# A change to a kernel

A Trainium2 kernel in Tile. Each change is traced through the code before it is run; then its result is given, and at the end why.

## The inputs

From the reference program:

~~~python
D_MODEL = 2048
BATCH = 1
SEQ = 256
DEPTH = 2
GRID_W = 64
CTX_LEN = 256
N_MIXERS = 3
EXPAND = 2
D_BRANCH = EXPAND * D_MODEL
FNET_GROUPS = 16
FNET_GROUP_DIM = D_BRANCH // FNET_GROUPS
ATTN_HEAD_DIM = 64
ATTN_Q_HEADS = D_BRANCH // ATTN_HEAD_DIM
ATTN_KV_HEADS = 8
ATTN_GROUP = ATTN_Q_HEADS // ATTN_KV_HEADS
WINDOW = 128
ATTN_BLOCK = 128
ROPE_BASE = 10000.0
GMLP_CHUNK = 128
GMLP_GROUPS = 16
GMLP_GROUP_DIM = D_BRANCH // GMLP_GROUPS
EPS = 1e-6
NEG_INF = -1e30
kernel_name = 'hybrid_fnet_swa_gmlp_prefix_dit'
_drawn_inputs = setup_inputs
def setup_inputs(seed: int = 0) -> dict:
    key = jax.random.key(seed)
    ks = jax.random.split(key, 18)
    n_of = [len(range(m, DEPTH, N_MIXERS)) for m in range(N_MIXERS)]
    kvw2 = 2 * ATTN_KV_HEADS * ATTN_HEAD_DIM
    def nrm(k, shape, s):
        return jax.random.normal(k, shape, jnp.float32) * s
    return {
        'x': nrm(ks[0], (BATCH, SEQ, D_MODEL), 1.0),
        'c': nrm(ks[1], (BATCH, D_MODEL), 1.0),
        'ctx': nrm(ks[2], (BATCH, CTX_LEN, D_MODEL), 1.0),
        'c_ctx': nrm(ks[3], (D_MODEL,), 1.0),
        'norm_g': 1.0 + nrm(ks[4], (DEPTH, D_MODEL), 0.02),
        'ada_w': nrm(ks[5], (DEPTH, D_MODEL, 3 * D_MODEL), 0.5 * D_MODEL ** -0.5),
        'ada_b': nrm(ks[6], (DEPTH, 3 * D_MODEL), 0.02),
        'w_out': nrm(ks[7], (DEPTH, D_BRANCH, D_MODEL), D_BRANCH ** -0.5),
        'fnet_w_in': nrm(ks[8], (n_of[0], D_MODEL, 2 * D_BRANCH), D_MODEL ** -0.5),
        'fnet_w_mix': nrm(ks[9], (n_of[0], FNET_GROUPS, FNET_GROUP_DIM, FNET_GROUP_DIM), FNET_GROUP_DIM ** -0.5),
        'attn_w_in': nrm(ks[10], (n_of[1], D_MODEL, 2 * D_BRANCH + kvw2), D_MODEL ** -0.5),
        'attn_sink': nrm(ks[11], (n_of[1], ATTN_Q_HEADS), 0.5),
        'gmlp_w_in': nrm(ks[12], (n_of[2], D_MODEL, 3 * D_BRANCH), D_MODEL ** -0.5),
        'gmlp_w_s': nrm(ks[13], (n_of[2], GMLP_GROUPS, GMLP_CHUNK, GMLP_CHUNK), GMLP_CHUNK ** -0.5),
        'gmlp_b_s': 1.0 + nrm(ks[14], (n_of[2], GMLP_GROUPS, GMLP_CHUNK), 0.02),
        'gmlp_ln_g': 1.0 + nrm(ks[15], (n_of[2], D_BRANCH), 0.02),
        'gmlp_ln_b': nrm(ks[16], (n_of[2], D_BRANCH), 0.02),
        'final_g': 1.0 + nrm(ks[17], (D_MODEL,), 0.02),
    }
def setup_inputs(seed=0):
    import zlib
    import numpy as np
    out = dict(_drawn_inputs(seed))
    spreads = {}
    factors = {'ctx': 4.084, 'norm_g': 8.0, 'ada_b': 4.499, 'attn_sink': 8.0, 'final_g': 2.823}
    for name, (base, spread) in spreads.items():
        noise = np.random.default_rng([zlib.crc32(name.encode()), seed]).standard_normal(out[name].shape)
        drawn = base * np.exp(spread * noise) if base else spread * noise
        out[name] = __import__('jax').numpy.asarray(drawn.astype(out[name].dtype))
    for name, factor in factors.items():
        out[name] = (out[name] * factor).astype(out[name].dtype)
    return out
~~~

## The kernel

This version passes the check below. Parts that the changes do not touch are left out, as marked.

~~~python
from contextlib import ExitStack, contextmanager, nullcontext
import numpy as np
import concourse.bass as bass
import concourse.tile as tile
from concourse import mybir
from concourse._compat import with_exitstack
from concourse.masks import make_identity
F32 = mybir.dt.float32
F32R = mybir.dt.float32r
F16 = mybir.dt.float16
AF = mybir.ActivationFunctionType
ALU = mybir.AluOpType
AX = mybir.AxisListType
P = 128
D = 2048
KT = D // P
DB = 4096
NB = DB // P
N = 256
# ... lines 20 to 26 left out
def tile_dit(ctx: ExitStack, tc: tile.TileContext, a: dict, out: bass.AP):
    nc = tc.nc
    V, S, PE, GP = nc.vector, nc.scalar, nc.tensor, nc.gpsimd
    const = ctx.enter_context(tc.tile_pool(name="const", bufs=1))
    rawp = ctx.enter_context(tc.tile_pool(name="raw", bufs=3))
    wsp = ctx.enter_context(tc.tile_pool(name="ws", bufs=6))
# ... lines 33 to 38 stand in the diff
        t = rawp.tile([P, D], F32, tag="raw", name="raw")
        n = src.shape[-1]
        last_dma[0] = (q or nc.sync).dma_start(t[:, :n], src).ins
        return t
    last_dma = [None]
    def act(dt=F32):
        return actp.tile([P, 512], dt, tag="act", name="act")
# ... lines 46 to 49 left out
    last_cast, last_sub = [None], [None]
    def split(h, l, src, eng=V):
        last_cast[0] = S.copy(h, src).ins
        last_sub[0] = eng.tensor_tensor(l, src, h.bitcast(F32), op=ALU.subtract).ins
    def half_split(t, i):
        h = wsp.tile([P, 1024], F32R, tag="ws", name="wh")
        l = wsp.tile([P, 1024], F32R, tag="ws", name="wl")
        split(h, l, t[:, i * 1024 : (i + 1) * 1024])
# ... lines 58 to 60 left out
    def squares(t, c):
        for i in range(2):
            junk = actp.tile([P, 1024], BF16, tag="act", name="sq")
# ... lines 64 to 84 left out
        V.tensor_scalar(s.bitcast(I32), s.bitcast(I32), 23, None, op0=ALU.logical_shift_left)
# ... lines 86 to 89 left out
        V.tensor_scalar(x, s.bitcast(I32), n, None, op0=ALU.logical_shift_right)
        return x
    def weight_scale(b, ea):
        x, up, dn = tiny(I32), tiny(), tiny()
        V.tensor_scalar(x, all_sum(b).bitcast(I32), 24, 23, op0=ALU.logical_shift_right, op1=ALU.logical_shift_left)
        V.tensor_scalar(up.bitcast(I32), x, -1.0, 204.0 * 2**23, op0=ALU.mult, op1=ALU.add)
        V.tensor_scalar(dn.bitcast(I32), x, ea, 2.0**23, op0=ALU.add, op1=ALU.max)
        return up, dn
    def col_sum(cols):
        t = tiny()
        V.tensor_reduce(t, cols, axis=AX.X, op=ALU.add)
        return as_b(t)
    def sum_scale(b):
        s, x, up = tiny(), tiny(I32), tiny()
        V.tensor_scalar(s, all_sum(b), 2.0**-70, None, op0=ALU.max)
        V.tensor_scalar(x, s.bitcast(I32), 24, 23, op0=ALU.logical_shift_right, op1=ALU.logical_shift_left)
        V.tensor_scalar(up.bitcast(I32), x, -1.0, 204.0 * 2**23, op0=ALU.mult, op1=ALU.add)
        return x, up
    def split16(t, i, up):
        w = wsp.tile([P, 2, 1024], F16, tag="ws", name="wf")
        src = t[:, i * 1024 : (i + 1) * 1024]
        last_cast[0] = S.activation(w[:, 0], src, AF.Copy, scale=up).ins
        last_sub[0] = V.scalar_tensor_tensor(w[:, 1], src, up, w[:, 0], op0=ALU.mult, op1=ALU.subtract).ins
        return w[:, 0], w[:, 1]
    def ws_split(t):
        return [half_split(t, i) for i in range(2)]
    def mm3(o, wh, wl, xh, xl, start, stop):
        PE.matmul(o, wh, xh, start=start, stop=False)
        PE.matmul(o, wh, xl, start=False, stop=False)
        return PE.matmul(o, wl, xh, start=False, stop=stop).ins
    def rsqrt(pool, src, w, tag, ahead=None, high=None):
# ... lines 121 to 129 left out
        V.tensor_tensor(t, r, r, op=ALU.mult)
# ... lines 131 to 133 left out
        V.scalar_tensor_tensor(r, t, 1.5, r, op0=ALU.add, op1=ALU.mult)
# ... lines 135 to 160 left out
        m = wsp.tile([P, 8, 127], F32, tag="ws", name="wm")
        fold_end[0] = V.tensor_tensor(m, v[:, :, 0, :], v[:, :, 1, :], op=ALU.subtract).ins
        if g < 2:
            t = wsp.tile([P, 8, 127], F32, tag="ws", name="wp")
# ... lines 165 to 173 left out
        l = wfp.tile([P, 8, 127], F32R, tag="wf", name=f"w{nm}l")
        h = wfp.tile([P, 8, 127], F32R, tag="wf", name=f"w{nm}h")
# ... lines 176 to 192 left out
    sx = sta.enter_context(tc.tile_pool(name="sx", reuse_waits="tile", bufs=1))
    with tc.tile_pool(name="st", reuse_waits="tile", bufs=1, side="right") as st:
# ... lines 195 to 202 left out
        sxd = std.enter_context(tc.tile_pool(name="sxd", reuse_waits="tile", bufs=1, side="right"))
# ... lines 204 to 214 left out
        def raw_st(src, until, slots=7, kind=None):
            slot = min([r for r in ring[:slots] if kind in (None, r[0])], key=lambda r: r[1])
# ... lines 217 to 267 left out
                hl = [wsp.tile([P, 1024], F32R, tag="ws", name=n_) for n_ in ("xh", "xl")]
# ... lines 269 to 307 left out
        def u_step(g, nm, k):
# ... lines 309 to 317 left out
            wh, wl = wu[g][k // 8][nm]
# ... lines 319 to 340 left out
        units = {2: (4, 5, 6), 3: (7, 8), 4: (9, 10, 11), 5: (12, 13), 6: (14, 15)}
# ... lines 342 to 391 left out
        wfp = us.enter_context(tc.tile_pool(name="wfp", reuse_waits="tile", bufs=8))
# ... lines 393 to 403 left out
        ua = us.enter_context(tc.tile_pool(name="ua", reuse_waits="tile", bufs=2))
# ... lines 405 to 408 left out
            mt = wsp.tile([P, 2, GD], F32, tag="ws", name="mt")
# ... lines 410 to 435 left out
        wsr = wsp.tile([P, 512], F32, tag="ws", name="wsr")
# ... lines 437 to 449 left out
        spw = wsp.tile([P, 1024], F32R, tag="ws", name="spw")
# ... lines 451 to 484 left out
            l = wsp.tile([P, 8, 127], F32R, tag="ws", name=f"w{nm}l")
            h = wsp.tile([P, 8, 127], F32R, tag="ws", name=f"w{nm}h")
# ... lines 487 to 493 left out
            m = wsp.tile([P, 8, 127], F32, tag="ws", name="wm")
# ... lines 495 to 538 left out
    up = us.enter_context(tc.tile_pool(name="up", reuse_waits="tile", bufs=2))
# ... lines 540 to 553 left out
    def h_scale(b):
        x = exponent(all_sum(b), 23)
        V.tensor_scalar(ea, x, -91.0, 2.0**23, op0=ALU.add, op1=ALU.mult)
        up = up_by(x, 268.0)
        for t in (gs0, sh0):
            V.tensor_scalar(t, t, up, None, op0=ALU.mult)
    for g in range(G):
# ... lines 561 to 617 left out
        def part(xs, ks=range(KT)):
# ... lines 619 to 621 left out
            for k in ks:
                for nm, c0, c1 in xs:
                    wh, wl = w[k // 8][nm]
# ... lines 625 to 652 left out
        def mix(g=g, mh=mh, ml=ml, ph=ph, pl=pl, pqh=pqh, pql=pql, sp=sp):
            for db in range(2):
# ... lines 655 to 665 left out
                ft = up.tile([P, 2, N], F32, tag="ft", name="ft")
# ... lines 667 to 682 left out
    def ada_jobs():
        for pieces in ((0,), (1, 2, 3)):
            for kh in range(2):
# ... lines 686 to 690 left out
                order = [(i, fg) for i in pieces for fg in range(8)]
                if kh == 1 and len(pieces) == 3:
                    thirds = [(3, fg) for fg in range(8)]
                    order = order[:4] + [o for pair in zip(order[4:12], thirds) for o in pair] + order[12:16]
                if True:
                    for i, fg in order:
                        for f in range(2):
                            q = slice(f * 1024, f * 1024 + 1024)
                            if f == 0:
                                wf = adat.tile([P, 1024], F32, tag="zr", name="zr", bufs=2)
                                nc.sync.dma_start(wf, a["adw"][i, kh, fg][:, q])
                            else:
                                wf = wsp.tile([P, 1024], F32, tag="ws", name="wa")
# ... lines 704 to 713 left out
    adat = lay0.enter_context(tc.tile_pool(name="adat", bufs=1))
# ... lines 715 to 720 left out
    ek, upk, dnk, kw = (keepc[:, c : c + 1] for c in range(4))
# ... lines 722 to 751 left out
    def half_scale(sw, sums_):
        x, up = sum_scale(sums_[0])
# ... lines 754 to 762 left out
    with tc.tile_pool(name="yp", reuse_waits="tile", bufs=32) as ypool:
        ys = []
# ... lines 765 to 783 left out
        def y_split0(i):
            for j in range(2):
                k = i % 16 * 2 + j
                if k < 28:
                    if i < 16:
                        t = (ypool if k > 1 else actp).tile([P, 1024], F16, tag="y" if k > 1 else "act", name="y")
                        h, l, up = t[:, 0:512], t[:, 512:1024], ysc[:, 1:2]
# ... lines 791 to 793 left out
                else:
                    h, l, up = act(F32R), act(F32R), osc[i // 16][1]
# ... lines 796 to 798 left out
        if True:
# ... lines 800 to 810 left out
            zt, sc, sb = {}, {}, {4 + i: as_b(nrm[:, 38 + 2 * i : 40 + 2 * i]) for i in range(2)}
# ... lines 812 to 817 left out
            for kg in range(4):
# ... lines 819 to 828 left out
                for j in range(4):
                    k = kg * 4 + j
                    wh, wl = w[j // 2]
# ... lines 832 to 840 left out
            for b in range(4, NB):
# ... lines 842 to 851 left out
                for k in range(KT):
# ... lines 853 to 865 left out
                    wh, wl = w[k // 8]
# ... lines 867 to 906 left out
        def h1_scale():
# ... lines 908 to 912 left out
            up = up_by(x, 268.0)
# ... lines 914 to 920 left out
        for i in range(32):
# ... lines 922 to 952 left out
            with tc.issue_after(last_sub[0]):
                for _ in range(ada_rate.get(i, 1)):
                    next(ada)
            edge = kg in (0, 15)
            for j, b in [(j, b) for b in range(8) for j in range(2)] if edge else [(j, b) for j in range(2) for b in range(8)]:
                q = slice(b * P, (b + 1) * P)
# ... lines 959 to 964 left out
                with tc.issue_after(st_end[0]) if last else nullcontext():
                    e = mm3(o[b], w[j][0][:, q], w[j][1][:, q], *yy[i, j], kg + j == 0, kg * 2 + j == NB - 1)
# ... lines 967 to 970 left out
    x1d = dram.tile([2, P, D], F32, name="x1d")
    gated = dram.tile([1, D], F32, name="gated")
# ... lines 973 to 989 left out
    V.tensor_tensor(r4l, r4, r4h.bitcast(F32), op=ALU.subtract)
# ... lines 991 to 998 left out
        for c, tb in ((0, 0), (0, 1), (1, 0), (1, 1), (2, 0)):
            x1_turn(tb, c)
    r_ps = [psum()[:, 0:N] for _ in range(2)]
# ... lines 1002 to 1007 left out
    l1c = ctx.enter_context(tc.tile_pool(name="l1c", reuse_waits="tile", bufs=1))
# ... lines 1009 to 1014 left out
    def roped(dst, src, tb, pool, tag="rt", eng=V, tab=rope):
        t2 = pool.tile([P, 512], F32, tag=tag, name="rt")
        sv = src.rearrange("p (h d) -> p h d", d=64)
        eng.tensor_tensor(dst.rearrange("p (h d) -> p h d", d=64), sv, tab[:, 0, tb, :].unsqueeze(1).broadcast_to([P, 8, 64]), op=ALU.mult)
        s4 = src.rearrange("p (h a t i) -> p h a t i", a=2, t=2, i=16)
        t4 = t2.rearrange("p (h a t i) -> p h a t i", a=2, t=2, i=16)
        sn = tab[:, 1, tb, :].rearrange("p (a t i) -> p a t i", a=2, t=2)
# ... lines 1022 to 1028 stand in the diff
        ksc = h1p.tile([P, 7], F32, name="ksc", bufs=1)
        kx, ku, hdn = (ksc[:, c : c + 1] for c in (4, 5, 6))
        sqs1 = h1p.tile([P, 8, 2], F32, name="sqs1", bufs=1)
        ident16 = h1p.tile([P, P], F16, name="ident16", bufs=1)
        S.copy(ident16, ident)
        kT = []
        with tc.tile_pool(name="kvp", reuse_waits="tile", bufs=2) as kvp:
            ends = []
            oner = kvp.tile([P, P], F32R, name="oner", bufs=1)
            S.activation(oner, ident, AF.Identity, bias=1.0, scale=0.0)
            for k in range(KT):
                if k % 2 == 0:
                    zx.append(h1p.tile([P, 1024], F16, tag="h1", name="hzx"))
                z2 = zx[k // 2][:, k % 2 * 512 : k % 2 * 512 + 512], kvp.tile([P, 512], F16, tag="hz", name="hz", bufs=16)
                t = kvp.tile([P, 512], F32, tag="ht", name="ht")
                for s in range(2):
                    q = slice(s * N, (s + 1) * N)
                    h, l = (z2[s][:, c : c + N] for c in (0, N))
                    V.scalar_tensor_tensor(t[:, q], x1[k][:, q], gsz[:, k, s : s + 1], r_bc1[:, q] if k else r_ps[s], op0=ALU.mult, op1=ALU.mult)
                    with tc.issue_after(a_end) if (k, s) == (0, 1) else nullcontext():
                        a_ = S.activation(h, t[:, q], AF.Identity, bias=shz[:, k, s : s + 1]).ins
                    with tc.issue_after(e) if (k, s) == (0, 1) else nullcontext():
                        e = V.scalar_tensor_tensor(l, t[:, q], shz[:, k, s : s + 1], h, op0=ALU.add, op1=ALU.subtract).ins
# ... lines 1052 to 1059 left out
                hz.append(z2)
            scn = kvp.tile([P, 27], F32, name="scn", bufs=1)
            def sums2(act_only):
                for n in range(len(pend)):
                    t, c = pend.pop(0)
# ... lines 1065 to 1068 left out
            def loads2(n):
                for j in [next(scans1) for _ in range(n)]:
# ... lines 1071 to 1073 left out
            o = [[psum() for _ in range(2)] for _ in range(4)]
            for kg in range(8):
                with tc.issue_after(ends[max(kg * 2 - 1, 0)][0] if kg else sq_end[0]), tc.issue_after(ends[max(kg * 2 - 1, 0)][1]):
                    if kg:
                        wr = raw(a["wkv"][kg])
                    w = []
                    for i in range(2):
                        w.append(split16(wr, i, upk) if kg or i else w0)
                        with tc.issue_after(last_cast[0]), tc.issue_after(ends[min(kg * 4 + i * 2 + 1, 15)][0]):
# ... lines 1083 to 1086 left out
                if kg == 7:
                    with tc.issue_after(last_sub[0]):
                        V.tensor_scalar(rope, rope, dnk, None, op0=ALU.mult)
                        V.tensor_scalar(hdn, dnk, 0.5, None, op0=ALU.mult)
                for j in range(2):
                    k = kg * 2 + j
                    wh, wl = w[j]
                    for tb in range(4):
                        zt, c = hz[k][tb // 2], tb % 2 * P
                        for kv in range(2):
                            q = slice(kv * 512, (kv + 1) * 512)
                            mm3(o[tb][kv], zt[:, c : c + P], zt[:, N + c : N + c + P], wh[:, q], wl[:, q], k == 0, k == KT - 1)
# ... lines 1099 to 1141 left out
        def layer1_f32(sl):
# ... lines 1143 to 1155 left out
                n = rawp.tile([P, D], F32, tag="raw", name="raw")
# ... lines 1157 to 1162 left out
            def head(h, r, q, kT, v, oo):
                pT = wsp.tile([P, 4, N], F32, tag="ws", name="pT")
                for tb in range(2):
# ... lines 1166 to 1170 left out
                    S.activation(p, o, AF.Exp, bias=m[:, 0:1], scale=-1.0, accum_out=m[:, 1:2])
# ... lines 1172 to 1179 left out
                for kb in range(4):
                    PE.matmul(oo, v[:, kb], pT[:, kb], start=kb == 0, stop=kb == 3)
            for hk in range(8):
                oq = [psum() for _ in range(2)]
                for kg in range(4):
                    w = raw(a["wq"][hk, kg])
                    for k in range(kg * 4, kg * 4 + 4):
                        for tb in range(2):
                            PE.matmul(oq[tb], hT[:, k, tb * P : (tb + 1) * P], w[:, k % 4 * 512 : k % 4 * 512 + 512], start=k == 0, stop=k == KT - 1)
                qT = wsp.tile([P, 4, N], F32, tag="ws", name="qT")
                for tb in range(2):
                    qr = act()
                    roped(qr, oq[tb], tb, actp, "act", tab=tab)
                    o = psum()
                    for j in range(4):
                        PE.transpose(o[:, j * P : (j + 1) * P], qr[:, j * P : (j + 1) * P], ident)
                    S.copy(qT[:, :, tb * P : (tb + 1) * P], o.rearrange("p (j c) -> p j c", j=4))
                two = actp.tile([P, 4, 2, 64], F32, tag="act", name="two")
                for i in range(2):
                    V.tensor_copy(two[:, :, i], kv[0][:, :, hk * 64 : hk * 64 + 64])
# ... lines 1200 to 1204 left out
                for j in range(4):
                    b = hk * 4 + j
                    oo, oz = psum()[:, 0:N], psum()[:, 0:N]
                    for hh in range(2):
                        r = slice(hh * 64, hh * 64 + 64)
                        head(2 * b + hh, r, qT[:, j], kT, kv[1][:, :, hk * 64 : hk * 64 + 64], oo[r])
                    w = raw(a["wz1"][b])
                    for k in range(KT):
                        PE.matmul(oz, w[:, k * P : (k + 1) * P], hT[:, k], start=k == 0, stop=k == KT - 1)
                    t = act()[:, 0:N]
                    S.activation(t, oz, AF.Tanh, scale=0.5)
                    V.scalar_tensor_tensor(t, t, 1.0, oz, op0=ALU.add, op1=ALU.mult)
                    V.scalar_tensor_tensor(yT[:, b], oo, 0.5, t, op0=ALU.mult, op1=ALU.mult)
            row = raw(gated.broadcast_to([P, D]))
            for nm, kn, c0, cn in (("wo1a", 4, 0, 1), ("wo1b", 2, 512, 2), ("wo1c", 4, 1536, 1)):
                o = [[psum() for _ in range(cn)] for _ in range(2)]
                for kg in range(NB // kn):
                    w = wsp.tile([P, 1024], F32, tag="ws", name="w"), wsp.tile([P, 1024], F32, tag="ws", name="w")
# ... lines 1223 to 1229 left out
                for tb in range(2):
                    for c in range(cn):
                        q = slice(c0 + c * 512, c0 + c * 512 + 512)
# ... lines 1233 to 1235 left out
            row = raw(a["fg"].broadcast_to([P, D]))
            for tb in range(2):
                n = rawp.tile([P, D], F32, tag="raw", name="raw")
                S.activation(n, xt[tb], AF.Square, accum_out=s1[:, tb : tb + 1])
                V.scalar_tensor_tensor(xt[tb], xt[tb], rsqrt(sl, s1[:, tb : tb + 1], 1, f"t{tb}"), row, op0=ALU.mult, op1=ALU.mult)
                nc.sync.dma_start(out[tb * P : (tb + 1) * P], xt[tb])
        y1 = []
        raw1, fin = [None], []
# ... lines 1244 to 1250 stand in the diff
                if n % 2 == 0:
# ... lines 1252 to 1264 stand in the diff
            def out_scale():
                V.tensor_reduce(yq[:, 18:19], yq[:, 0:12], axis=AX.X, op=ALU.add)
                o = psum()
                for c, i, st in ((0, 16, True), (0, 17, False), (1, 18, True)):
                    PE.matmul(o[:, c : c + 1], ones.broadcast_to([P, P]), yq[:, i : i + 1], start=st, stop=i > 16)
                V.tensor_scalar(yq[:, 28:30], o[:, 0:2], 2.0**-70, None, op0=ALU.max)
                V.tensor_scalar(yq[:, 20:22].bitcast(I32), yq[:, 28:30].bitcast(I32), 24, 23, op0=ALU.logical_shift_right, op1=ALU.logical_shift_left)
                V.tensor_scalar(yq[:, 22:24].bitcast(I32), yq[:, 20:22].bitcast(I32), -1.0, 204.0 * 2**23, op0=ALU.mult, op1=ALU.add)
                V.tensor_tensor(ub, uw, uy, op=ALU.mult)
# ... lines 1274 to 1280 stand in the diff
                    yf[j * 2 + i] = t[:, i * N : i * N + N], t[:, 512 + i * N : 512 + i * N + N]
            def y_parts(k):
                return yf[k] if k < 24 else (yh[k][:, 0:N], yh[k][:, N : 2 * N])
            def w_scaled(t, i):
                h, l = (wsp.tile([P, 1024], F32R, tag="ws", name=n_) for n_ in ("wh", "wl"))
                src = t[:, i * 1024 : (i + 1) * 1024]
                last_cast[0] = S.activation(h, src, AF.Copy, scale=ub).ins
                last_sub[0] = V.scalar_tensor_tensor(l, src, ub, h.bitcast(F32), op0=ALU.mult, op1=ALU.subtract).ins
                return h, l
            def o1_step(k, os_, wh, wl):
                while len(yh) <= min(k + 4, NB - 1) and (len(yh) < 28 or fin):
                    y_split(len(yh))
# ... lines 1293 to 1299 stand in the diff
                    PE.transpose(o[:, tb * P : (tb + 1) * P], kr[tb][:, hp * P : (hp + 1) * P], ident)
                t = act()
                S.activation(t, o, AF.Copy, scale=ku)
                kT.append(t)
            def d_turn(half):
# ... lines 1305 to 1307 left out
                V.tensor_scalar(dsc[:, half * 4 : half * 4 + 4], o[:, 0::P], dnk, dnk, op0=ALU.mult, op1=ALU.mult)
            def prep_kk(hk):
                kkh = at.tile([P, 512], F16, tag="kkh", name="kkh")
                kkl = at.tile([P, 512], F16, tag="kkl", name="kkl")
                b = (hk % 2) * 64
                src = kT[hk // 2][b : b + 64, :]
                for c in (0, 64):
                    S.copy(kkh[c : c + 64, :], src)
# ... lines 1316 to 1340 stand in the diff
                if hk:
                    nc.sync.dma_start_transpose(qt[:, :, tb, :], f)
                else:
                    pe_turn(qt, f, tb)
            def pe_turn(ft, f, tb):
                o = pp.tile([P, 8, P], F16, tag="ps", name="ps")
# ... lines 1347 to 1439 stand in the diff
                qt, sc = qq[hk]
                pt = {}
                mx, sm, es = (at.tile([P, 2, 2], F32, tag=n_, name=n_) for n_ in ("mx", "sm", "es"))
                so = {}
                for tb in range(2):
                    for hh in range(2):
                        so[hh, tb] = psum()
                    for n, (jj, kx_) in enumerate(((j, kkh), (4 + j, kkh), (j, kkl))):
                        for hh in range(2):
                            r = slice(hh * 64, hh * 64 + 64)
                            pe_last[0] = PE.matmul(so[hh, tb], qt[r, jj, tb, :], kx_[r, :], start=n == 0, stop=n == 2).ins
                    for hh in range(2):
                        o = so[hh, tb]
                        V.tensor_tensor_reduce(o, o, mask[:, tb, :], sc[:, tb : tb + 1], nsink[:, 2 * b + hh : 2 * b + hh + 1], ALU.add, ALU.min, mx[:, hh, tb : tb + 1])
                for tb in range(2):
                    for hh in range(2):
                        pt[hh, tb] = at.tile([P, 512], F32, tag="p", name="p", bufs=4)
# ... lines 1457 to 1462 stand in the diff
                fs = {}
                for tb in range(2):
                    for hh in range(2):
                        if b < 31:
                            f = at.tile([P, 1024], F16, tag="f", name="f", bufs=4)
                        else:
                            f = actp.tile([P, 1024], F16, tag="act", name="f")
                            fs[hh, tb] = f
                        s1 = sm[:, hh, tb : tb + 1]
                        fa = S.activation(f[:, 0:512], pt[hh, tb], AF.Copy, scale=s1).ins
# ... lines 1473 to 1530 stand in the diff
            nc.gpsimd.dma_start(gbc, gated.broadcast_to([P, D]))
            x2 = [[], []]
            def x2_load(c):
                for tb in range(2):
# ... lines 1535 to 1537 left out
            fg = fp.tile([P, D], F32, name="fg")
            nc.gpsimd.dma_start(fg, a["fg"].broadcast_to([P, D]))
            ss = fp.tile([P, 9], F32, name="ss")
            sum_end = [None]
            def evac(tb, cb, o, c0=0, c1=512, col=None, square=True):
                col = tb * 4 + cb if col is None else col
                q, qx = slice(cb * 512 + c0, cb * 512 + c1), slice(c0, c1)
# ... lines 1545 to 1551 left out
            with tc.issue_after(f_last[0]), tc.issue_after(f_last[1]):
                for j in range(3):
                    y_half(j)
            def first_rest():
                for k in range(28, NB, 2):
                    w = w1_next()
                    for i in range(2):
                        o1_step(k + i, oA, *(t[:, i * 512 : (i + 1) * 512] for t in w))
                S.activation(gbc[:, 512:], gbc[:, 512:], AF.Copy, scale=dn1)
                for tb in range(2):
                    evac(tb, 0, oA[tb])
            smp = [act() for _ in range(2)]
            for d, w in zip(smp, (a["wq"].rearrange("h g p c -> p (h g) c"), a["wz1"].rearrange("n p c -> p n c"))):
                nc.gpsimd.dma_start(d.rearrange("p (n c) -> p n c", c=16), w[:, :, 0:16])
            def check():
# ... lines 1567 to 1571 left out
                for j in range(12, 16):
                    S.activation(act(), y1[j], AF.Square, accum_out=yq[:, j : j + 1])
# ... lines 1574 to 1581 left out
                V.tensor_scalar(c[:, 2:3], c[:, 2:3], upk, upk, op0=ALU.mult, op1=ALU.mult)
                V.tensor_scalar(c[:, 3:4], o[:, 64:65], float(P), None, op0=ALU.is_equal)
                V.scalar_tensor_tensor(fine, c[:, 2:3], 2048.0, c[:, 3:4], op0=ALU.is_ge, op1=ALU.mult)
            o = [[psum() for _ in range(2)] for _ in range(2)]
            for kg in range(16):
                if kg == 2:
                    first_rest()
                t = raw(a["wo1b"][kg])
                with tc.issue_after((turned if kg else f_last)[0]), tc.issue_after((turned if kg else f_last)[1]):
                    w = [split16(t, i, uw) if kg < 12 else w_scaled(t, i) for i in range(2)]
                if kg + 3 < 12:
                    with tc.issue_after(last_cast[0]), tc.issue_after(last_sub[0]):
# ... lines 1594 to 1596 left out
                for j in range(2):
                    k = kg * 2 + j
                    wh, wl = w[j]
                    for tb in range(2):
                        for c in range(2):
                            q = slice(c * 512, (c + 1) * 512)
# ... lines 1603 to 1621 left out
                wide = rawp.tile([P, D], F32, tag="raw", name="wide")
# ... lines 1623 to 1689 left out
def _tables():
# ... lines 1691 to 1708 left out
    pos = np.stack([np.floor(tok / 64), tok % 64], 1)
# ... lines 1710 to 1720 left out
def _layout(i):
# ... lines 1722 to 1736 left out
    wf = i["fnet_w_in"][0]
# ... lines 1738 to 1776 left out
~~~

## The check

Each version is built for the chip and then run in the instruction-level simulator with its race detector on. The run must end, and the outputs must be finite and agree with the reference within bounds. A version can fail by a data race, a semaphore race, a deadlock, NaN or inf, wrong values, a read of memory that it has not written, or a refusal by the build. The simulator fills memory that was never written with NaN and refuses most reads of bytes that still belong to an earlier tile. Tile gives a tile its slot at its first write; tiles of one tag take their slots in the order in which the code first writes them, while other ready work may be reordered; a deadlock over slots is found when the kernel is built. The race detector takes semaphore waits and drains, with what follows from them, as order. Queue order serves between TensorE's matmuls and transposes, except in the row-tile case below; on another engine it does not order a compute instruction's write after an earlier compute instruction's read, whatever the distance. It also counts as data races, when nothing orders them, two engines on one PSUM bank and 32-partition quadrant, reads included; two matmuls from different row tiles of one tiling mode into one bank and quadrant; and two Pool instructions in which different Q7 cores both read or both write the same 16 partitions, the cores being counted from each operand's start partition. A wait on an engine's compute instruction covers its earlier compute instructions. Most reads of SBUF or PSUM bytes last written under another tensor's name are refused, padding included.

## Change 1, to the kernel above

~~~diff
--- before.py
+++ after.py
@@ -33,6 +33,7 @@
     actp = ctx.enter_context(tc.tile_pool(name="act", bufs=33))
     pp = ctx.enter_context(tc.tile_pool(name="ps", bufs=8, space=bass.MemoryType.PSUM))
     dram = ctx.enter_context(tc.tile_pool(name="dram", bufs=1, space=bass.MemoryType.DRAM))
+    sp_engine = mybir.EngineType.SP
     def psum():
         return pp.tile([P, 512], F32, tag="ps", name="ps")
     def raw(src, q=None):
@@ -1022,7 +1023,7 @@
         for t in range(2):
             eng.tensor_tensor(t4[:, :, :, t, :], s4[:, :, :, 1 - t, :], sn[:, :, t, :].unsqueeze(1).broadcast_to([P, 8, 2, 16]), op=ALU.mult)
         eng.tensor_tensor(dst, dst, t2, op=ALU.add)
-    with tc.tile_pool(name="h1", reuse_waits="tile", bufs=16) as h1p:
+    with tc.tile_pool(name="h1", reuse_waits="tile", bufs=12) as h1p:
         hz, zx = [], []
         v01, vs = [], []
         dsc = h1p.tile([P, 8], F32, name="dsc", bufs=1)
@@ -1244,7 +1245,6 @@
         oA, kg1, yh = [], [0], []
         with tc.tile_pool(name="at", reuse_waits="tile", bufs=2) as at:
             kk, qq, obs, szs = {}, {}, {}, {}
-            defer = []
             def w1_next():
                 n = kg1[0]
                 kg1[0] += 1
@@ -1252,13 +1252,13 @@
                     raw1[0] = raw(a["wo1a"][n // 2])
                 return half_split(raw1[0], n % 2)
             def y_split(k):
-                t = (h1p if k < 28 else fin[0]).tile([P, 512], F32R, tag="h1" if k < 28 else "ys", name="ys", bufs=16 if k < 28 else 4)
+                t = (h1p if k < 28 else fin[0]).tile([P, 512], F32R, tag="h1" if k < 28 else "ys", name="ys", bufs=12 if k < 28 else 4)
                 split(t[:, 0:N], t[:, N : 2 * N], y1[k // 2][:, (k % 2) * N : (k % 2 + 1) * N], GP if k < 24 else V)
                 yh.append(t)
-            ypairs, ynext, f_last = [], [0], []
+            ynext, f_last = [0], [None, None]
             uw, uy, ub, dn1 = (yq[:, c : c + 1] for c in (22, 23, 24, 25))
-            def y_sums(n, i):
-                while ynext[0] < min(n, len(ypairs)) and ypairs[ynext[0]] <= i - 2:
+            def y_sums(n):
+                while ynext[0] < n:
                     j = ynext[0]
                     ynext[0] += 1
                     S.activation(act(), y1[j], AF.Square, accum_out=yq[:, j : j + 1])
@@ -1274,7 +1274,7 @@
                 V.tensor_scalar(dn1.bitcast(I32), yq[:, 20:21].bitcast(I32), yq[:, 21:22].bitcast(I32), -27.0 * 2**23, op0=ALU.add, op1=ALU.add)
             yf = {}
             def y_half(j):
-                t = h1p.tile([P, 1024], F16, tag="h1", name="yf", bufs=16)
+                t = fin[0].tile([P, 1024], F16, tag="yf", name="yf", bufs=12)
                 S.activation(t[:, 0:512], y1[j], AF.Copy, scale=uy)
                 V.scalar_tensor_tensor(t[:, 512:1024], y1[j], uy, t[:, 0:512], op0=ALU.mult, op1=ALU.subtract)
                 for i in range(2):
@@ -1293,7 +1293,7 @@
                 for tb in range(2):
                     r = mm3(os_[tb], yh[k][:, tb * P : (tb + 1) * P], yh[k][:, N + tb * P : N + (tb + 1) * P], wh, wl, k == 0, k == NB - 1)
                 return r
-            slot, turned = [0], [None, None]
+            turned = [None, None]
             def k_turn(hp):
                 o = psum()
                 for tb in range(4):
@@ -1316,25 +1316,23 @@
                 for c in (0, 64):
                     (GP if hk else V).tensor_tensor(kkl[c : c + 64, :], src, kkh[b : b + 64, :], op=ALU.subtract)
                 kk[hk] = (kkh, kkl)
-            def finish_q(hk, oq):
+            def q_squares(hk, oq):
                 sq = at.tile([P, 2, 3], F32, tag="sq", name="sq")
+                qt = at.tile([P, 8, 2, P], F16, tag="qt", name="qt")
+                qq[hk] = qt, sq[:, :, 2]
+                qw[hk] = oq, sq, [act(), act()]
                 for tb in range(2):
                     S.activation(act(), oq[tb], AF.Square, scale=dnk, accum_out=sqs1[:, hk, tb : tb + 1])
-                x, up, sc = (sq[:, :, c] for c in range(3))
-                qr = [act(), act()]
-                roped(qr[0], oq[0], 0, actp, "act")
+            def q_scale(hk):
+                x, up, sc = (qw[hk][1][:, :, c] for c in range(3))
                 V.tensor_scalar(x, sqs1[:, hk], 2.0**-70, None, op0=ALU.max)
                 V.tensor_scalar(x.bitcast(I32), x.bitcast(I32), 24, 23, op0=ALU.logical_shift_right, op1=ALU.logical_shift_left)
                 V.tensor_scalar(up.bitcast(I32), x.bitcast(I32), -1.0, 204.0 * 2**23, op0=ALU.mult, op1=ALU.add)
-                roped(qr[1], oq[1], 1, actp, "act")
                 V.tensor_scalar(sc.bitcast(I32), x.bitcast(I32), kx.bitcast(I32), -30.0 * 2**23 - 2.0**31, op0=ALU.add, op1=ALU.add)
-                if hk:
-                    prep_kk(hk)
-                qt = at.tile([P, 8, 2, P], F16, tag="qt", name="qt")
-                qq[hk] = qt, sc
-                for tb in range(2):
-                    defer.append((slot[0], lambda tb=tb: q_parts(hk, tb, qt, qr[tb], up[:, tb : tb + 1])))
-            def q_parts(hk, tb, qt, qr, up):
+            def q_rope(hk, tb):
+                roped(qw[hk][2][tb], qw[hk][0][tb], tb, actp, "act")
+            def q_parts(hk, tb):
+                qt, qr, up = qq[hk][0], qw[hk][2][tb], qw[hk][1][:, tb, 1:2]
                 f = actp.tile([P, 1024], F16, tag="act", name="fq")
                 S.activation(f[:, 0:512], qr, AF.Copy, scale=up)
                 V.scalar_tensor_tensor(f[:, 512:1024], qr, up, f[:, 0:512], op0=ALU.mult, op1=ALU.subtract)
@@ -1347,93 +1345,90 @@
                 for j in range(8):
                     pe_last[0] = PE.transpose(o[:, j, :], f[:, j * P : (j + 1) * P], ident16).ins
                 return (S.copy if tb == 0 else V.tensor_copy)(ft[:, :, tb, :], o).ins
-            def units():
-                order = [("q", 0)]
-                for hk in range(8):
-                    if hk < 7:
-                        order.append(("q", hk + 1))
-                    order += [("z", b) for b in range(hk * 4, hk * 4 + 4)]
-                for kind, n in order:
+            pe_last, chain = [None], {}
+            @contextmanager
+            def in_order():
+                traced = nc.cur_bb.bb.instructions
+                n = len(traced)
+                yield
+                for i in traced[n:]:
+                    if i.engine in (last_cast[0].engine, last_sub[0].engine, sp_engine):
+                        if i.engine in chain:
+                            tc.add_manual_dep(i, chain[i.engine], mybir.DependencyInfo(mybir.DependencyClass.NoSync, mybir.DependencyReason.DATA), reason="issue_after")
+                        chain[i.engine] = i.name
+            order = [("q", 0)]
+            for hk in range(8):
+                if hk < 7:
+                    order.append(("q", hk + 1))
+                order += [("z", b) for b in range(hk * 4, hk * 4 + 4)]
+            srcs = [(kind, n, i) for kind, n in order for i in range(4 if kind == "q" else 1)]
+            ulist = [(kind, n, i * 2 + j) for kind, n, i in srcs for j in range(2)] + [("o", n, 0) for n in range(14)]
+            wq_, rt, wt, oq_, oz_ = {}, {}, {}, {}, {}
+            def load(r):
+                if r < len(srcs):
+                    kind, n, i = srcs[r]
+                    rt[r] = raw(a["wq"][n, i] if kind == "q" else a["wz1"][n])
+                elif r < len(srcs) + 7:
+                    rt[r] = raw(a["wo1a"][r - len(srcs)])
+            def wtile(j, w, dt):
+                if j % 4 == 3:
+                    return at.tile([P, w], dt, tag="wx", name="wx", bufs=2)
+                return wsp.tile([P, w], dt, tag="ws", name="wf")
+            def cast(r):
+                if r < len(srcs):
+                    h, l = wtile(r, D, F16), wtile(r, D, F16)
+                    last_cast[0] = S.activation(h, rt[r], AF.Copy, scale=upk).ins
+                    wt[r] = h, l
+            def sub(r):
+                if r < len(srcs):
+                    h, l = wt[r]
+                    last_sub[0] = V.scalar_tensor_tensor(l, rt[r], upk, h, op0=ALU.mult, op1=ALU.subtract).ins
+                    load(r + 3)
+            def o_split(u):
+                n = ulist[u][1]
+                h, l = (wtile(n, 1024, F32R) for _ in range(2))
+                split(h, l, rt[len(srcs) + n // 2][:, n % 2 * 1024 : n % 2 * 1024 + 1024])
+                wt["o", n] = h, l
+                if n % 2:
+                    load(len(srcs) + n // 2 + 3)
+            def emit_unit(p):
+                if p >= len(ulist):
+                    return
+                kind, n, i = ulist[p]
+                with tc.issue_after(pe_last[0]) if pe_last[0] else nullcontext():
+                    if kind == "o":
+                        if n == 0:
+                            oA.extend([psum(), psum()])
+                        h, l = wt.pop(("o", n))
+                        for j in range(2):
+                            pe_last[0] = o1_step(n * 2 + j, oA, *(t[:, j * 512 : (j + 1) * 512] for t in (h, l)))
+                        return
+                    h, l = (t[:, p % 2 * 1024 : p % 2 * 1024 + 1024] for t in wt[p // 2])
                     if kind == "q":
-                        oq = []
-                        for kg in range(4):
-                            for i in range(2):
-                                yield kind, n, kg * 2 + i, oq
+                        if i == 0:
+                            oq_[n] = [psum(), psum()]
+                        for j in range(2):
+                            k = i * 2 + j
+                            q = slice(j * 512, (j + 1) * 512)
+                            for tb in range(2):
+                                t = hz[k][0]
+                                pe_last[0] = mm3(oq_[n][tb], t[:, tb * P : (tb + 1) * P], t[:, N + tb * P : N + (tb + 1) * P], h[:, q], l[:, q], k == 0, k == KT - 1)
                     else:
-                        oz = []
-                        for i in range(2):
-                            yield kind, n, i, oz
-                for k in range(14):
-                    yield "o", k, 0, None
-            ulist = list(units())
-            raws1 = {}
-            pos = [0]
-            def prep(u):
-                kind, n, i, _ = u
-                if kind == "o":
-                    return w1_next()
-                src = (kind, n, i // 2)
-                if src not in raws1:
-                    raws1[src] = raw(a["wq"][n, i // 2] if kind == "q" else a["wz1"][n])
-                return split16(raws1[src], i % 2, upk)
-            ready = {}
-            pe_last = [None]
-            def emit_unit():
-                if pos[0] >= len(ulist):
-                    return
-                u = ulist[pos[0]]
-                if pos[0] not in ready:
-                    ready[pos[0]] = prep(u)
-                if pos[0] + 1 < len(ulist):
-                    ready[pos[0] + 1] = prep(ulist[pos[0] + 1])
-                w = ready.pop(pos[0])
-                pos[0] += 1
-                kind, n, i, o = u
-                if kind == "o":
-                    if n == 0:
-                        oA.extend([psum(), psum()])
-                    for j in range(2):
-                        pe_last[0] = o1_step(n * 2 + j, oA, *(t[:, j * 512 : (j + 1) * 512] for t in w))
-                    return
-                wh, wl = w
-                if kind == "q":
-                    if i == 0:
-                        o += [psum(), psum()]
-                    if (n, i) == (0, 4):
-                        with tc.issue_after(last_cast[0]):
-                            prep_kk(0)
-                    for j in range(2):
-                        k = i * 2 + j
-                        q = slice(j * 512, (j + 1) * 512)
-                        for tb in range(2):
+                        if (n % 2, i) == (0, 0):
+                            oz_[n // 2] = psum()
+                        o = oz_[n // 2][:, n % 2 * N : n % 2 * N + N]
+                        for k in range(i * 8, i * 8 + 8):
+                            q = slice((k % 8) * P, (k % 8 + 1) * P)
                             t = hz[k][0]
-                            pe_last[0] = mm3(o[tb], t[:, tb * P : (tb + 1) * P], t[:, N + tb * P : N + (tb + 1) * P], wh[:, q], wl[:, q], k == 0, k == KT - 1)
-                    if i == 7:
-                        finish_q(n, o)
-                else:
-                    if i == 0:
-                        o.append(psum())
-                    for k in range(i * 8, i * 8 + 8):
-                        q = slice((k % 8) * P, (k % 8 + 1) * P)
-                        t = hz[k][0]
-                        pe_last[0] = mm3(o[0][:, 0:N], wh[:, q], wl[:, q], t[:, 0:N], t[:, N : 2 * N], k == 0, k == KT - 1)
-                    if i == 1:
-                        th = at.tile([P, N], F32, tag="th", name="th", bufs=3)
-                        zs = o[0][:, 0:N]
-                        S.activation(th, zs, AF.Tanh, scale=hdn)
-                        V.scalar_tensor_tensor(th, th, 1.0, zs, op0=ALU.add, op1=ALU.mult)
-                        szs[n] = th
-                        emit_y(n)
-            ydone = set()
-            def emit_y(blk):
-                if blk not in szs or (blk, 1) not in obs or blk in ydone:
-                    return
-                ydone.add(blk)
-                if blk % 2 == 0:
-                    y1.append(act())
-                V.scalar_tensor_tensor(y1[blk // 2][:, (blk % 2) * N : (blk % 2 + 1) * N], obs[blk, 1], dsc[:, blk // 4 : blk // 4 + 1], szs.pop(blk), op0=ALU.mult, op1=ALU.mult)
-                if blk % 2:
-                    ypairs.append(slot[0] // 2)
+                            pe_last[0] = mm3(o, h[:, q], l[:, q], t[:, 0:N], t[:, N : 2 * N], k == 0, k == KT - 1)
+            def gate(m):
+                th = at.tile([P, 512], F32, tag="th", name="th", bufs=2)
+                S.activation(th, oz_[m], AF.Tanh, scale=hdn)
+                V.scalar_tensor_tensor(th, th, 1.0, oz_.pop(m), op0=ALU.add, op1=ALU.mult)
+                szs[m] = th
+            def emit_y(m):
+                y1.append(act())
+                V.scalar_tensor_tensor(y1[m], obs.pop(m), dsc[:, m // 2 : m // 2 + 1], szs.pop(m), op0=ALU.mult, op1=ALU.mult)
             def stage_s(b):
                 hk, j = b // 4, b % 4
                 kkh, kkl = kk[hk]
@@ -1457,6 +1452,7 @@
                         S.activation(pt[hh, tb], so[hh, tb], AF.Exp, bias=mx[:, hh, tb : tb + 1], scale=-1.0, accum_out=sm[:, hh, tb : tb + 1])
                 for hh in range(2):
                     S.activation(es[:, hh], mx[:, hh], AF.Exp, bias=sink[:, 2 * b + hh : 2 * b + hh + 1])
+                yield
                 V.scalar_tensor_tensor(sm, sm, 1.0 / PS, es, op0=ALU.mult, op1=ALU.add)
                 V.reciprocal(sm, sm)
                 ft = [at.tile([P, 8, 2, P], F16, tag="ft", name="ft", bufs=4) for _ in range(2)]
@@ -1473,58 +1469,104 @@
                         f_last[:] = fa, V.scalar_tensor_tensor(f[:, 512:1024], pt[hh, tb], s1, f[:, 0:512], op0=ALU.mult, op1=ALU.subtract).ins
                         if b < 31:
                             nc.sync.dma_start_transpose(ft[hh][:, :, tb, :], f)
-                return ft, fs
+                yield ft, fs
             def stage_o(blk, pair):
                 hk = blk // 4
-                oo = psum()[:, 0:N]
+                if blk % 2 == 0:
+                    obs[blk // 2] = psum()
+                oo = obs[blk // 2][:, blk % 2 * N : blk % 2 * N + N]
                 steps = [(kb, c, j) for kb in range(4) for c, j in ((0, kb), (64, kb), (0, 4 + kb))]
                 for n, (kb, c, j) in enumerate(steps):
                     for hh, ft in enumerate(pair):
                         pe_last[0] = PE.matmul(oo[hh * 64 : hh * 64 + 64, :], v01[kb][:, hk, c : c + 64], ft[:, j, :, :].rearrange("p t q -> p (t q)"), start=n == 0, stop=n == len(steps) - 1).ins
-                obs[blk, 1] = oo
-                emit_y(blk)
-            first = 11
-            for i in range(first):
-                emit_unit()
-                if i == 2:
+            qw = {}
+            for r in range(3):
+                load(r)
+            for r in range(6):
+                cast(r)
+                sub(r)
+                emit_unit(r * 2)
+                if r == 1:
                     for hp in range(4):
                         k_turn(hp)
-                if i == 5:
+                if r == 2:
                     for half in range(2):
                         d_turn(half)
-            while defer:
-                defer.pop(0)[1]()
-            def filler(n):
-                for _ in range(n):
-                    j = slot[0]
-                    slot[0] += 1
-                    with tc.issue_after(pe_last[0]):
-                        emit_unit()
-                    if defer and defer[0][0] + 2 < j:
-                        defer.pop(0)[1]()
+                    with tc.issue_after(last_cast[0]):
+                        prep_kk(0)
+                emit_unit(r * 2 + 1)
+                if r == 3:
+                    q_squares(0, oq_[0])
+                    q_rope(0, 0)
+                    q_scale(0)
+                    q_rope(0, 1)
+            for tb in range(2):
+                q_parts(0, tb)
+            cast(6)
+            sub(6)
+            cast(7)
+            def split_for(p, n):
+                for u in range(p, p + n):
+                    if u < 128 and u % 2 == 0:
+                        cast(u // 2)
+                        sub(u // 2)
+                    elif 128 <= u < len(ulist):
+                        o_split(u)
             pts = {}
             for b in range(33):
-                if b % 4 == 0:
-                    while defer:
-                        defer.pop(0)[1]()
-                y_sums(12, 2 * b if b < 30 else 99)
-                if b == 31:
-                    out_scale()
-                if b < 32:
-                    with tc.issue_after(pe_last[0]):
-                        pts[b] = stage_s(b)
-                filler(4 if b < 32 else 1)
-                if b:
-                    ft, fs = pts.pop(b - 1)
-                    if fs:
+                p = 12 + 4 * b
+                hk = b // 4
+                with in_order():
+                    if b % 4 in (2, 3) and b < 32:
+                        gate(hk * 2 + b % 4 - 2)
+                    if b == 31:
+                        out_scale()
+                    if b < 32:
                         with tc.issue_after(pe_last[0]):
-                            for (hh, tb), f in fs.items():
-                                turned[tb] = pe_turn(ft[hh], f, tb)
-                        filler(1)
-                    with tc.issue_after(pe_last[0]):
-                        stage_o(b - 1, ft)
-                if b == 32:
-                    filler(1)
+                            st_ = stage_s(b)
+                            next(st_)
+                    if b % 2 and b > 2:
+                        emit_y((b - 3) // 2)
+                    if p < 128:
+                        sub(p // 2 + 1)
+                    if b < 32:
+                        pts[b] = next(st_)
+                    if b % 4 == 1 and hk < 7:
+                        q_squares(hk + 1, oq_[hk + 1])
+                        q_rope(hk + 1, 0)
+                    if p + 4 < 128:
+                        cast(p // 2 + 2)
+                        sub(p // 2 + 2)
+                    else:
+                        split_for(p + 4, 2)
+                    if b % 4 == 1 and hk < 7:
+                        q_scale(hk + 1)
+                        q_rope(hk + 1, 1)
+                    if b % 4 == 2 and hk < 7:
+                        q_parts(hk + 1, 0)
+                        q_parts(hk + 1, 1)
+                    if p + 4 < 128:
+                        cast(p // 2 + 3)
+                    else:
+                        split_for(p + 6, 2)
+                    if b % 4 == 3 and hk < 7:
+                        prep_kk(hk + 1)
+                    if b % 2 and 4 < b < 28 or b == 31:
+                        y_sums(min((b - 3) // 2, 12))
+                    for u in range(4 if b < 32 else 1):
+                        emit_unit(p + u)
+                    if b:
+                        ft, fs = pts.pop(b - 1)
+                        if fs:
+                            with tc.issue_after(pe_last[0]):
+                                for (hh, tb), f in fs.items():
+                                    turned[tb] = pe_turn(ft[hh], f, tb)
+                            emit_unit(p + 1)
+                        with tc.issue_after(pe_last[0]):
+                            stage_o(b - 1, ft)
+                    if b == 32:
+                        emit_y(15)
+            kg1[0] = 14
         with tc.tile_pool(name="fin", reuse_waits="tile", bufs=1) as fp:
             fin.append(fp)
             gbc = fp.tile([P, D], F32, name="gbc")
~~~

### Trace

1. Hunks in order.
- `sp_engine` is a new name for the SP engine type.
- `h1` goes from 16 to 12 buffers; `y_split` follows with `bufs=12`.
- `defer` is dropped. `f_last` becomes a two-element list. `y_sums` loses its second argument.
- `y_half` moves its `yf` tiles from tag `h1` to a 12-slot tag in `fin`.
- `slot` is dropped. `finish_q` becomes `q_squares`, `q_scale`, `q_rope` and `q_parts`.
- `units`, `prep` and the old `emit_unit` become `in_order`, `srcs`, `ulist`, `load`, `wtile`, `cast`, `sub`, `o_split`, `emit_unit(p)`, `gate` and `emit_y(m)`. The weight tiles use tags `ws` (6 slots) and `wx` (2 slots); `th` is now 512 wide with 2 slots.
- `stage_s` becomes a generator; `stage_o` shares one bank between two blocks.
- The driver loop is rewritten under `in_order()`, and `kg1[0] = 14` is set at the end.

2. Counts. `srcs` holds 8·4 + 32 = 64 entries, so `ulist` has 128 units plus 14 "o" units, 128 to 141. q0 is 0–7, q1 is 8–15, z0–3 is 16–23, and z28–31 is 120–127. The loop emits `p = 12 + 4 * b` onward: b=0 gives 12–15, b=28 gives 124–127, b=29 gives 128–131, b=31 gives 136–139, and b=32 gives 140. Unit 141 comes from `emit_unit(p + 1)` because `fs` is filled for b=31. All 142 units are emitted once, and `kg1[0] = 14` makes `w1_next` resume with `wo1a[7]`. Closed.

3. Do `gate` and `emit_y` find their inputs? oz 0 is units 16–19, at b=1; `gate(0)` runs at b=2. oz 15 is units 124–127, at b=28; `gate(15)` runs at b=31. `emit_y((b - 3) // 2)` runs m=0 at b=3, after `stage_o(1)` at b=2, and m=14 at b=31; m=15 follows at b=32. With two `th` slots, b=7 holds `gate(2)` and `gate(3)` only, since m=1 was emitted at b=5. Closed.

4. Does `out_scale` read unwritten columns of `yq[:, 0:12]`? `y_sums(min((b - 3) // 2, 12))` gives 1 at b=5 and 12 at b=27, so all twelve are written before b=31. Columns 16 and 17 are not written in the printed lines ahead of this point, and the diff does not touch their writers.

5. PSUM, eight banks. b=1 holds oq_1 (2), so (4), oz_0 (1) and obs_0 (1), which is 8. b=3 holds oz_1, obs_0, so (4) and oq_2 (2), also 8; obs_1 then takes a bank freed by `gate(1)`, the exponentials or `emit_y(0)`, all traced earlier. b=29 holds oz_14, oz_15, obs_13 and so (4), and `oA` wants 2 more; the so banks free after exponentials already ahead in the order. Two matmuls into halves of one bank run one group after the other on disjoint columns. The Trainium skill's PSUM page says `first_mm` clears bits, not data, so the finished half survives. Closed.

6. Raw slots, 3. `load(r + 3)` follows `sub(r)`, so tile r has had both its readers. `o_split` with n odd loads `len(srcs) + n // 2 + 3`: n=1 gives 67, n=7 gives 70, the last legal one. Closed.

7. Weight slots in the steady state. `wtile` sends j % 4 == 3 to `wx` and the rest to `ws`, two tiles each. At loop step b, casts reach source 9+2b before the units of sources 6+2b and 7+2b are emitted. Four consecutive sources are three `ws` pairs (6 tiles) and one `wx` pair (2 tiles). That fits exactly. Through b=27 it closes.

8. The change of kind at b=28, p=124. `sub(63)` runs, then `split_for(128, 2)` and `split_for(130, 2)`, so `o_split` for n=0..3. An "o" unit takes a whole pair for itself, where a source pair served two units. Sources 62 (`ws`) and 63 (`wx`) are still unread. n=0 and n=1 fill `ws` to six. n=2 needs source 62 freed, which waits for units 124 and 125, traced later. Is that a cycle? Those units need only `wt[62]`, `hz`, a bank and the earlier `stage_s(28)` matmuls, none of which lies behind n=2 on ACT. PE can be scheduled past the stalled ACT copy. n=3 waits the same way for 126 and 127, whose data came from `sub(63)`. A stall, no cycle.

9. b=29, p=128. Before the emission come `split_for(132, 2)` and `split_for(134, 2)`. n=4 has 4 % 4 = 0, so `wtile` takes `ws`. The six `ws` slots hold h and l of n=0, 1 and 2. The first write of n=4 is `S.copy(h, src)` in `split`, on ACT. It needs a tile of n=0, 1 or 2 released, the earliest being n=0, read by unit 128: `o1_step(0)` and `o1_step(1)`.

10. What does unit 128 need? `o1_step` begins with `while len(yh) <= min(k + 4, NB - 1) ...: y_split(len(yh))`. `yh` starts as `[]` and only `y_split` appends to it, called here for the first time. So `yh[0]` to `yh[4]` are made inside unit 128, each by `S.copy` on ACT and a subtract on GpSimd. The matmul `mm3(os_[tb], yh[k]...)` reads them.

11. Can those ACT copies overtake the blocked copy of n=4? Both are traced inside the same `with in_order():` body. After it, every instruction on `last_cast[0].engine` (ACT) gets `tc.add_manual_dep(i, chain[i.engine], ...)` on its traced predecessor. The split of n=4 is traced before `emit_unit(p + u)`, so the copy for `yh[0]` must be issued after it. `y_split` has no exemption from the chain.

12. The circle: ACT copy of n=4 → a `ws` slot → matmuls of n=0 (those of n=1 and n=2 also follow it) → `yh[0]` → its ACT copy → chained behind the ACT copy of n=4. No reordering is left, because the edge is explicit and `ws` tiles are given slots in code order. `wx` cannot help: the choice is fixed by n, and it holds n=3.

13. Correcting the margin of step 7: it holds only while one pair serves two units. In the "o" phase the look-ahead is four further pairs over four live ones, twice what the eight slots hold.

14. Remaining places. In `h1`, 8 `zx` tiles leave 4 free slots; the fifth `ys` tile waits for the last z matmul that reads `zx[0]`, earlier on PE. `yf` in `fin` is first written after `fin.append(fp)`. SBUF growth in `at` is 8 KiB for `wx` and 1 KiB for `th`, against 8 KiB returned by `h1`; the full total cannot be formed.

15. Weighing. Steps 9 to 12 give a slot cycle that exists on every schedule and is met when slots are assigned, before any run. No data race or wrong value was found ahead of it, and the space balance is nearly even. The expected failure is a deadlock over the `ws` slots at b=29, reported by the build.

Verdict before the run: it deadlocks (chance of passing: 6 in 100).

### Result

The version deadlocked.

~~~text
DeadlockException: Deadlock detected!
Tile wf_16257 (needed by I-16259, InstTensorCopy from kernel.py::53) is waiting for a slot of tag 'ws' of pool 'ws' (bufs=6); all of that tag's slots are held by wf_16061, wf_16062, wf_16065, wf_16066, wf_16071, wf_16072.
Tile raw_16265 (needed by I-16266, InstDMACopy from kernel.py::42) is waiting for a slot of tag 'raw' (without tag= or offset=, a tile's tag is its name) of pool 'raw' (bufs=3); all of that tag's slots are held by raw_16039, raw_16069, raw_16079.
If the tiles on a line above must be live at the same time, raise bufs= for their tag or give some of them another tag.
  line 1815, in kernel: with tile.TileContext(nc, schedule_with_timeline_sim=True) as tc:
~~~

## Trying a fix

Steps 9 to 12 hold. wf_16257 is the first tile of n=4, needed by the `S.copy` in `split`; wf_16061 to wf_16072 are the pairs of n=0, 1 and 2. raw_16265 is load(69), behind n=5. Splits from n=4 on must follow `emit_unit` of n-4.

~~~diff
--- before.py
+++ after.py
@@ -1538,5 +1538,5 @@
                         cast(p // 2 + 2)
                         sub(p // 2 + 2)
-                    else:
+                    elif b == 28:
                         split_for(p + 4, 2)
                     if b % 4 == 1 and hk < 7:
@@ -1548,5 +1548,5 @@
                     if p + 4 < 128:
                         cast(p // 2 + 3)
-                    else:
+                    elif b == 28:
                         split_for(p + 6, 2)
                     if b % 4 == 3 and hk < 7:
@@ -1556,4 +1556,6 @@
                     for u in range(4 if b < 32 else 1):
                         emit_unit(p + u)
+                        if p >= 128:
+                            split_for(p + u + 4, 1)
                     if b:
                         ft, fs = pts.pop(b - 1)
~~~

Units 128 to 131 keep their splits at b=28. Each later pair is split just after the unit four earlier, whose slots are of the same tag, so its wait points back in the chain; n=13 is split after unit 137. Loads 69 and 70 follow n=5 and n=7. `fin` now holds about 48 KiB against about 56 KiB in `at`. A race or a left-out reader that the deadlock hid is the main risk, and it weighs less than the closed counts. Chance of passing: 75 in 100.

The patched version passed the check.

The pass bears out the slot cycle and the closed counts, in the simulator only, since the patched version was not run on a chip. "must follow `emit_unit` of n-4" is too strong: tracing the `y_split` tiles ahead would also cut the circle. The patch cures the fault. It gives up splitting n=4 and later ahead of all the units of the step in which the split is traced; each is still traced before its own unit, right after the unit four earlier. `in_order` still reads `last_sub[0].engine` after its body; in the patched version that is VectorE at b=29 and b=30 only because a weight split comes last. At b=31 the last split is that of yh[27] in unit 139, which is on VectorE because `y_split` takes `V` from k=24 on.

## Why change 1 failed

The rule comes from the code and the message: a chained write may not wait on a release that needs later work of its own chain. Before the change no chain pinned each engine to traced order, so the `y_split` copies could go ahead of a stalled weight split, and `prep` ran only one unit ahead. The patch makes each wait from n=4 on point back to matmuls already traced.

On a chip. The build stops while the instructions are being ordered, so no program exists and nothing reaches a chip.

The trace in hindsight. The verdict was right, by the right cause. Steps 9 to 12 decided it.

Step 10 is short: "`yh[0]` to `yh[4]` are made inside unit 128". That unit runs k=0 and k=1, so it makes yh[0] to yh[5], six tiles.

Step 14 names `yf` but leaves its size out of the space sum: 12 slots of 2 KiB, 24 KiB in `fin`. Step 15's "the space balance is nearly even" rests on that incomplete sum; the patched version builds with the same tiles.

Step 4's columns 16 and 17 rest on left-out lines; the pass settles them as far as the check goes. The trace named no separate second fault, and none showed.

To carry over. When a change pins each engine's order to the traced order, check for every prefetch write into a full tag that the work releasing its slot needs nothing traced later on that same engine, including tiles made lazily inside the consumer, as `y_split` was.
